# A change to a kernel

A Trainium2 kernel in raw Bass. Each change is traced through the code before it is run; then its result is given, and at the end why.

## The inputs

From the reference program:

~~~python
D_MODEL = 1024
BATCH = 1
SEQ = 2048
DEPTH = 2
DEC_BATCH = 8
DEC_SEQ = 8
PAST_LEN = 8192
PAGE_SIZE = 128
ATTN_HEADS = 8
KV_HEADS = 2
HEAD_DIM = 64
Q_PER_KV = ATTN_HEADS // KV_HEADS
ATTN_WIDTH = ATTN_HEADS * HEAD_DIM
KV_WIDTH = KV_HEADS * HEAD_DIM
WINDOW = 128
ROPE_THETA = 10000.0
HG_HEADS = 4
HG_DK = 128
HG_DV = 128
HG_KW = HG_HEADS * HG_DK
HG_VW = HG_HEADS * HG_DV
HG_CHUNK = 64
MIX_WIDTH = ATTN_WIDTH + HG_VW
IN_COLS = 2 * ATTN_WIDTH + 2 * KV_WIDTH + 2 * HG_KW + 2 * HG_VW
PLE_DIM = 256
DN_ALPHA = (2 * DEPTH) ** 0.25
DN_BETA = (8 * DEPTH) ** -0.25
NORM_EPS = 1e-5
NEG_INF = -1e30
kernel_name = 'hymba_swa_sink_hgrn2_deepnorm_decode_step'
_drawn_inputs = setup_inputs
def setup_inputs(seed: int = 0) -> dict:
    key = jax.random.key(seed)
    ks = jax.random.split(key, 20)
    cache_w = min(WINDOW, PAST_LEN)
    f32 = jnp.float32
    col_scale = jnp.concatenate([
        jnp.ones((ATTN_WIDTH + KV_WIDTH,), f32),
        jnp.full((KV_WIDTH,), DN_BETA, f32),
        jnp.ones((ATTN_WIDTH + 2 * HG_KW,), f32),
        jnp.full((HG_VW,), DN_BETA, f32),
        jnp.ones((HG_VW,), f32)])
    w_in = jax.random.normal(ks[7], (DEPTH, D_MODEL, IN_COLS), f32) * D_MODEL ** -0.5 * col_scale
    return {
        'x_prompt': jax.random.normal(ks[0], (BATCH, SEQ, D_MODEL), f32),
        'x_sample': jax.random.normal(ks[1], (DEC_BATCH, DEC_SEQ, D_MODEL), f32),
        'cache_k_win': jax.random.normal(ks[2], (DEPTH, DEC_BATCH, cache_w, KV_HEADS, HEAD_DIM), f32),
        'cache_v_win': jax.random.normal(ks[3], (DEPTH, DEC_BATCH, cache_w, KV_HEADS, HEAD_DIM), f32),
        'state_hgrn': 0.3 * jax.random.normal(ks[4], (DEPTH, DEC_BATCH, HG_HEADS, HG_DK, HG_DV), f32),
        'p_prompt': jax.random.normal(ks[5], (DEPTH, BATCH, SEQ, PLE_DIM), f32),
        'p_sample': jax.random.normal(ks[6], (DEPTH, DEC_BATCH, DEC_SEQ, PLE_DIM), f32),
        'w_in': w_in,
        'attn_sinks': 0.5 * jax.random.normal(ks[8], (DEPTH, ATTN_HEADS), f32),
        'attn_norm_g': 1.0 + 0.02 * jax.random.normal(ks[9], (DEPTH, ATTN_WIDTH), f32),
        'hg_lb_logits': 0.5 * jax.random.normal(ks[10], (DEPTH, HG_KW), f32),
        'hg_norm_g': 1.0 + 0.02 * jax.random.normal(ks[11], (DEPTH, HG_VW), f32),
        'w_out': jax.random.normal(ks[12], (DEPTH, MIX_WIDTH, D_MODEL), f32) * MIX_WIDTH ** -0.5 * DN_BETA,
        'ln_g': 1.0 + 0.02 * jax.random.normal(ks[13], (DEPTH, D_MODEL), f32),
        'ln_b': 0.02 * jax.random.normal(ks[14], (DEPTH, D_MODEL), f32),
        'w_ple_proj': jax.random.normal(ks[15], (DEPTH, PLE_DIM, D_MODEL), f32) * PLE_DIM ** -0.5,
        'w_ple_gate': jax.random.normal(ks[16], (DEPTH, D_MODEL, D_MODEL), f32) * D_MODEL ** -0.5,
    }
def setup_inputs(seed=0):
    import zlib
    import numpy as np
    out = dict(_drawn_inputs(seed))
    spreads = {}
    factors = {'attn_sinks': 8.0, 'attn_norm_g': 8.0, 'hg_norm_g': 8.0}
    for name, (base, spread) in spreads.items():
        noise = np.random.default_rng([zlib.crc32(name.encode()), seed]).standard_normal(out[name].shape)
        drawn = base * np.exp(spread * noise) if base else spread * noise
        out[name] = __import__('jax').numpy.asarray(drawn.astype(out[name].dtype))
    for name, factor in factors.items():
        out[name] = (out[name] * factor).astype(out[name].dtype)
    return out
~~~

## The kernel

This version passes the check below. Parts that the changes do not touch are left out, as marked.

~~~python
from contextlib import ExitStack
import numpy as np
import concourse.bass as bass
from concourse import mybir
F32 = mybir.dt.float32
F32R = mybir.dt.float32r
BF16 = mybir.dt.bfloat16
I32 = mybir.dt.int32
ALU = mybir.AluOpType
ACT = mybir.ActivationFunctionType
AX = mybir.AxisListType
P = 128
DEPTH = 2
D = 1024
KC = D // P
SEQ = 2048
DEC_BATCH, DEC_SEQ = 8, 8
DEC = DEC_BATCH * DEC_SEQ
NT = SEQ // P + 1
# ... lines 20 to 23 left out
AW, KVW = HEADS * HD, KV * HD
QK = AW + KVW
WIN = 128
GH, DK = 4, 128
GW = GH * DK
# ... lines 29 to 31 left out
PC = PLE // P
# ... lines 33 to 38 left out
NEAR = 32
# ... lines 40 to 43 left out
PARTS = 2 * KC + PC
# ... lines 45 to 59 left out
    def __init__(self, sem, begun=0):
        self.sem, self.begun = sem, begun
    def at(self, value):
        return self.sem, value + self.begun
def following_phase(S, counts):
    return {n: Signal(signal.sem, signal.begun + counts.get(n, 0)) for n, signal in S.items()}
def wait(eng, signal, value):
    if not isinstance(value, int) or value > 0:
        eng.wait_ge(*signal.at(value))
# ... lines 69 to 74 stand in the diff
    return (n - 1) % NT if isinstance(n, int) else n - 1
def semaphores(nc, ctx, names):
    return {n: Signal(ctx.enter_context(nc.semaphore(n))) for n in names.split()}
def split_products(pe, out, xh, xl, wh, wl, chunks, first, last):
    for c in chunks:
        for a, b in ((xh, wh), (xh, wl), (xl, wh)):
            mm = pe.matmul(out, a[:, c, :], b[:, c, :], start=(first and c == chunks[0] and a is xh and b is wh),
                           stop=(last and c == chunks[-1] and a is xl))
# ... lines 83 to 88 stand in the diff
    **counted(NT - 1, "attnT_done summed ssq_ps"),
    **counted(KV * NT, "max_done nmax_done sinkd_done exp_done den_done rden_done pT_ps"),
    **counted(KV * (NT - 1), "folded divided unfolded"),
    **counted(1, "normed pT_act pT_dve pnT_sb kcT_ps kcT_sb zeroed sink_done"),
    "w_high": KC + PARTS, "w_split": KC + PARTS, "part_in": 16 * PARTS, "part_st": 32 * PARTS, "gains_in": 16, "masks_done": 2, "tables_in": 3 * 16, "rotation_in": 3 * 16, "kc_in": 16, "vn_in": 16 * (1 + DEC_BATCH),
    "win_st": 16 * (2 + 2 * DEC_BATCH + 3), "regrouped": 16 * 17, "mix_st0": 64 * (PAIRS + 1), "mix_st1": 64 * PAIRS,
    "x_in0": 16 * (PAIRS + 1), "x_in1": 16 * PAIRS}
# ... lines 96 to 105 stand in the diff
    **counted(NT, "h_high h_low gate_ps tanh_done ple_ps blend y_done"),
    **counted(16 * NT, "m_in row_in p_in"), "ln_in": 32, "y_st0": 16 * (PAIRS + 1), "y_st1": 16 * PAIRS,
    "yT_sb": NT, "yT_st": 64 * NT,
    "hT_ps": 3, "h_turned": NT - 3, "h_moved": 256 * (NT - 3)}
class Weights:
    def __init__(self, nc, name, chunks, cols, arrived, counts, rows, gain=lambda c: None, beside=(), apart=0):
# ... lines 112 to 114 left out
        if apart:
            self.sections = []
            with ExitStack() as space:
                for k, size in enumerate((apart, chunks - apart)):
                    shape = [P, size, cols]
                    with nc.sbuf_tensor(f"{name}_whole{k}", shape, F32) as whole:
# ... lines 121 to 124 left out
        with nc.sbuf_tensor(name + "_whole", shape, F32) as self.whole:
            pass
        with ExitStack() as space:
            self.low = space.enter_context(nc.sbuf_tensor(name + "_low", shape, F32R))
            self.high = space.enter_context(nc.sbuf_tensor(name + "_high", shape, F32R))
            self.beside = {n: space.enter_context(nc.sbuf_tensor(name + "_" + n, shape, dt)) for n, shape, dt in beside}
    def of(self, c):
# ... lines 132 to 138 left out
    def load_part(self, sp, dram, layer, c, part):
        _, low, high = self.of(c)
        to = (high, low)[part]
        sp.dma_start(to.bitcast(F32), dram["w_parts"][layer, part, c]).then_inc(self.arrived[c], 16)
# ... lines 143 to 148 left out
    def load(self, sp, dram, layer, first, last):
        for c in range(first, last):
            sp.dma_start(self.of(c)[0], self.rows(dram, layer, c)).then_inc(self.arrived[c], 16)
    def round(self, act, S, layer, c):
        act.wait_ge(self.arrived[c], self.counts(c, layer))
        whole, _, high = self.of(c)
        act.activation(high, whole, ACT.Copy,
                       scale=1.0 if self.gain(c) is None else self.gain(c)).then_inc(S["w_high"].sem, 1)
# ... lines 157 to 168 left out
def by_quarters(columns):
    return columns.rearrange("p (j q t) -> p q j t", j=4, q=4)
# ... lines 171 to 174 left out
class RecurrenceLead:
# ... lines 176 to 178 left out
        self.raw = raw
        self.layer, self.dram, self.S, self.weights = layer, dram, S, weights
# ... lines 181 to 185 left out
        S = self.S
# ... lines 187 to 189 left out
        S = self.S
# ... lines 191 to 197 left out
    def split_low(self, eng, n):
        S = self.S
        eng.wait_ge(*S["x_high"].at(n + 1))
        if n == 0:
            for q in range(4):
                part = eng.tensor_tensor(quarter(self.xl[0][:, :, :], q), strided(self.raw[0][:, :, :], q),
                                         quarter(self.xh[0][:, :, :].bitcast(F32), q), ALU.subtract)
        else:
            part = eng.tensor_tensor(self.xl[n][:, :, :], self.raw[n][:, :, :], self.xh[n][:, :, :].bitcast(F32), ALU.subtract)
        part.then_inc(S["x_split"].sem, 1)
    def project_high(self, pe, whats, c):
        S, w = self.S, self.weights
# ... lines 210 to 217 left out
        S, w = self.S, self.weights
# ... lines 219 to 223 left out
class OutputLead:
    def __init__(self, nc, layer, dram, S, weights, second):
        with nc.psum_tensor(f"o{layer}_MX", [P, D], F32) as self.MX, nc.psum_tensor(f"o{layer}_HT", [P, D], F32) as self.HT:
            pass
        with ExitStack() as space:
            def sb(name, shape, dt=F32):
                return space.enter_context(nc.sbuf_tensor(f"o{layer}_" + name, shape, dt))
            self.mraw = sb("mraw", [P, KC, P])
            mh, ml = (sb(f"{n}0", [P, KC, P], F32R) for n in ("mh", "ml"))
            self.hh = sb("hh", [P, KC, P], F32R)
            with nc.sbuf_tensor(f"o{layer}_hT", [P, KC, P], F32) as self.hT:
# ... lines 235 to 239 left out
            self.xrow, self.ln_g, self.ln_b = sb("xrow", [P, D]), sb("ln_g", [P, D]), sb("ln_b", [P, D])
            self.mh, self.ml = ([a, sb(f"{n}1", [P, KC, P], F32R)] for n, a in (("mh", mh), ("ml", ml)))
            self.hb = [sb(f"hb{k}", [P, D]) for k in range(2)]
            self.th = sb("th", [P, D])
            sb("gates", [P, 640])
            self.praw, self.ph, self.pl = sb("praw", [P, PC, P]), sb("ph", [P, PC, P], F32R), sb("pl", [P, PC, P], F32R)
        self.layer, self.dram, self.S, self.weights = layer, dram, S, weights
# ... lines 247 to 253 stand in the diff
        sp.dma_start(self.praw[:, :, :], self.dram["pT"][self.layer, token_tile(0)]).then_inc(self.S["p_in"].sem, 16)
    def load_norm(self, sp):
        for to, name in ((self.ln_g, "ln_g"), (self.ln_b, "ln_b")):
            sp.dma_start(to[:, :], self.dram[name][self.layer].partition_broadcast(P)).then_inc(self.S["ln_in"].sem, 16)
    def split_high(self, act, n):
        act.wait_ge(*self.S["m_in"].at(16 * n + 16))
        wait(act, self.S["mix_ps"], n - 1)
        act.activation(self.high[n % 2][:, :, :], self.raw[n % 2][:, :, :], ACT.Copy).then_inc(self.S["m_high"].sem, 1)
# ... lines 262 to 266 left out
    def split_p_high(self, act):
        act.wait_ge(*self.S["p_in"].at(16))
        act.activation(self.ph[:, :, :], self.praw[:, :, :], ACT.Copy).then_inc(self.S["p_high"].sem, 1)
# ... lines 270 to 274 left out
        S, w = self.S, self.weights
# ... lines 276 to 284 left out
class AttentionLead:
    def __init__(self, nc, layer, dram, S, weights):
        with nc.sbuf_tensor(f"a{layer}_ahead_of_tables", [P, TABLES_AT], F32):
# ... lines 288 to 290 left out
        self.layer, self.dram, self.S, self.weights = layer, dram, S, weights
# ... lines 292 to 294 left out
    def load_tables(self, sp):
        for to, n in zip(self.tables, ("cos", "sin", "nsin")):
            sp.dma_start(to[:, :, :], self.dram[n][:, :, :]).then_inc(self.S["rotation_in"].sem, 16)
# ... lines 298 to 320 left out
def attention_phase(nc, block, layer, C, dram, S, weights, following, lead, given, prior, parts, tables):
    wh, wl = weights.high, weights.low
    with ExitStack() as ctx:
        def sb(name, shape, dt=F32):
            return ctx.enter_context(nc.sbuf_tensor(f"a{layer}_" + name, shape, dt))
        def ps(name, cols):
            return ctx.enter_context(nc.psum_tensor(f"a{layer}_" + name, [P, cols], F32))
# ... lines 328 to 336 left out
        attnT, squared, per_row = sb("attnT", [P, 4, P]), sb("squared", [P, 4, P]), sb("per_row", [P, P])
        u = sb("u", [P, AW])
        ones = sb("ones", [P, 1])
        ssq, ms, rstd = sb("ssq", [P, 1]), sb("ms", [P, 1]), sb("rstd", [P, 1])
        gate = [sb(f"gate{k}", [P, AW]) for k in range(2)]
        mixT = [sb(f"mixT{k}", [P, 4, P]) for k in range(2)]
# ... lines 343 to 363 left out
        own, before = slice(P, 2 * P), slice(0, P)
        part, part_high, part_low = (weights.beside[n] for n in ("part", "part_high", "part_low"))
        @block.sync
        def _(sp):
            def load_part(c):
                sp.dma_start(part[:, :], parts(dram, layer, c)).then_inc(S["part_in"].sem, 16)
            def exchange_part(c):
                sp.wait_ge(*S["w_split"].at(KC + c + 1))
                for i, of in enumerate((part_high, part_low)):
                    sp.dma_start(dram["w_parts"][layer, i, c], of[:, :].bitcast(F32)).then_inc(S["part_st"].sem, 16)
                if c + 1 < PARTS:
                    load_part(c + 1)
            def load_x(j, k):
                n = 2 * j + k
                wait(sp, S["x_split"], n - 1)
                sp.dma_start(xraw[k][:, :, :], dram["xT0" if layer == 0 else "xT1"][token_tile(n)])\
                        .then_inc((S["x_in0"], S["x_in1"])[k].sem, 16)
            def store_mix(j, k):
                n = 2 * j + k
                sp.wait_ge(*S["uT_out"].at(n + 1))
# ... lines 384 to 390 stand in the diff
                weights.load(sp, dram, 0, 0, KC)
                sp.dma_start(kc[:, :, :], dram["cache_k"][layer].rearrange("b w d -> w b d")).then_inc(S["kc_in"].sem, 16)
                for to, table in ((cos, dram["cos"]), (sin, dram["sin"]), (nsin, dram["nsin"])):
                    sp.dma_start(to[:, :, :], table[:, :, :]).then_inc(S["rotation_in"].sem, 16)
            for to, table in ((behind, dram["masks"][:, 1, 0:P]), (ahead, dram["masks"][:, 2, 0:P]),
                              (dec_rows, dram["masks"][:, 3, :])):
                sp.dma_start(to[:, :], table).then_inc(S["tables_in"].sem, 16)
# ... lines 398 to 412 left out
            sp.wait_ge(*S["normed"].at(1))
            for c in range(4):
                for g in range(4):
                    b = 4 * (c % 2) + g
                    to = dram["regroup"][b * DEC_SEQ:(b + 1) * DEC_SEQ, (c // 2) * 256:(c // 2 + 1) * 256]
                    sp.dma_start(to.rearrange("t (h d) -> h t d", h=4), so[32 * g:32 * g + 32, c, :])\
# ... lines 419 to 421 left out
            if layer > 0:
                sp.wait_ge(*prior["yT_st"].at(64 * NT))
# ... lines 424 to 430 stand in the diff
                load_x(j + 1, 1)
# ... lines 432 to 454 left out
            sp.wait_ge(*S["mix_st0"].at(64 * (PAIRS + 1)))
            sp.wait_ge(*S["mix_st1"].at(64 * PAIRS))
            sp.wait_ge(*S["part_st"].at(32 * PARTS))
        @block.gpsimd
        def _(pool):
# ... lines 460 to 472 left out
            def root(j, k):
                n = 2 * j + k
                wait(pool, S["scaled"], n)
                pool.wait_ge(*S["ms_done"].at(n + 1))
                pool.tensor_tensor(rstd[:, :], ms[:, :], C["neg_half"][:, 0:1], ALU.pow).then_inc(S["rstd_done"].sem, 1)
# ... lines 478 to 505 left out
        def _(act):
# ... lines 507 to 556 left out
            def copy_attnT(j, k):
# ... lines 558 to 560 left out
                for r in (0, 64):
                    copy = act.activation(attnT[:, :, r:r + 64], valued[r // 64][:, :, r:r + 64], ACT.Copy)
# ... lines 563 to 566 left out
                square.then_inc(S["squared"].sem, 1)
# ... lines 568 to 612 left out
                           accum_out=ssq[:, :]).then_inc(S["squared"].sem, 1)
            copy_v(1, 0)
            act.wait_ge(*S["gT_ps"].at(1))
            act.activation(mixT[0][:, :, :], T[:, :], ACT.Copy).then_inc(S["uT_out"].sem, 1)
# ... lines 617 to 725 left out
                    .then_inc(S["ms_done"].sem, 1)
# ... lines 727 to 741 left out
                    .then_inc(S["uT_out"].sem, 1)
# ... lines 743 to 766 left out
                side = dve.scalar_tensor_tensor(out=sides[rows, i, :], in0=ahead[rows, :], scalar=0.0, in1=C["ident"][rows, :],
                                                op0=ALU.is_ge, op1=ALU.add)
# ... lines 769 to 788 left out
                              rden[:, 0:4].unsqueeze(2).to_broadcast([P, 4, HD]), ALU.mult).then_inc(S["normed"].sem, 1)
# ... lines 790 to 794 left out
            dve.tensor_scalar(ms[:, :], ssq[:, :], 4.0 / AW, 4.0 * EPS, ALU.mult, ALU.add).then_inc(S["ms_done"].sem, 1)
# ... lines 796 to 843 left out
        def _(pe):
# ... lines 845 to 944 left out
            for c in range(4):
# ... lines 946 to 949 left out
                for g in range(4):
                    b = 4 * bh + g
                    q = q_dec[rows, b, :, :].rearrange("p h t -> p (h t)")
                    to = scores[32 * g:32 * g + 32, c, :]
# ... lines 954 to 1042 left out
def recurrence_phase(nc, block, layer, C, dram, S, weights, following, first_part, lead, given, prior):
    wh, wl = weights.high, weights.low
    with ExitStack() as ctx:
        def sb(name, shape, dt=F32):
            return ctx.enter_context(nc.sbuf_tensor(f"r{layer}_" + name, shape, dt))
        def ps(name, cols):
            return ctx.enter_context(nc.psum_tensor(f"r{layer}_" + name, [P, cols], F32))
# ... lines 1050 to 1054 left out
        mixT = u[:, :].rearrange("p (g t) -> p g t", g=GH)
        qG, kh, khT = sb("qG", [P, GH, P]), sb("kh", [P, GH, P]), sb("khT", [P, GW])
        decay, dec_s = sb("decay", [P, GH]), sb("dec_s", [P, GH, DEC_BATCH])
        ssq, ms, rstd = sb("ssq", [P, GH]), sb("ms", [P, GH]), sb("rstd", [P, GH])
# ... lines 1059 to 1065 left out
        gate = [sb(f"gate{k}", [P, GW]) for k in range(2)]
# ... lines 1067 to 1072 left out
        O, M = ps("O", 512), ps("M", 512)
# ... lines 1074 to 1079 left out
        def first(n):
            return isinstance(n, int) and n == 0
# ... lines 1082 to 1092 left out
        def _(sp):
            def load_x(n):
                wait(sp, S["x_split"], n)
# ... lines 1096 to 1102 stand in the diff
            def load_again(b, k):
                sp.wait_ge(*S["sd_read"].at(DEC_BATCH))
# ... lines 1105 to 1114 left out
            sp.wait_ge(*prior["mix_st0"].at(64 * (PAIRS + 1)))
            sp.wait_ge(*prior["mix_st1"].at(64 * PAIRS))
# ... lines 1117 to 1134 left out
                store_mix(n)
            sp.wait_ge(*S["x_split"].at(NT))
# ... lines 1137 to 1143 stand in the diff
            lead.load_m(sp, 1)
            sp.wait_ge(*S["low_read"].at(1))
# ... lines 1146 to 1149 left out
            sp.wait_ge(*S["qf_ps"].at(NT))
            sp.wait_ge(*S["sum_done"].at(NT))
# ... lines 1152 to 1158 stand in the diff
            following.load_part(sp, dram, layer, 2 * KC + 1, 1)
            store_mix(NT - 2)
            sp.wait_ge(*S["gate_done"].at(NT))
            lead.load_norm(sp)
            sp.wait_ge(*S["state_done"].at(NT))
            sp.dma_start(dram["sp"][layer].rearrange("h k v -> k h v"), state[:, :, :]).then_inc(sd_st[0].sem, 16)
# ... lines 1165 to 1169 left out
        def _(pool):
# ... lines 1171 to 1183 left out
            def tile(n, levels):
# ... lines 1185 to 1190 left out
                pool.tensor_tensor(qG[:, :, :], qG[:, :, :], qT[:, :, :], ALU.mult).then_inc(S["ends_prod"].sem, 1)
# ... lines 1192 to 1195 left out
            def root(n):
                wait(pool, S["u_done"], n)
                wait_apart(pool, S["passed"], S["squared"], n + 1)
                pool.tensor_scalar(ms[:, :], ssq[:, :], 1.0 / DK, EPS, ALU.mult, ALU.add).then_inc(S["ms_done"].sem, 1)
                pool.wait_ge(*S["ms_done"].at(n + 1))
                pool.tensor_tensor(rstd[:, :], ms[:, :], C["neg_half"][:, 0:GH], ALU.pow).then_inc(S["rstd_done"].sem, 1)
# ... lines 1202 to 1206 left out
            pool.wait_ge(*prior["mix_st0"].at(64 * (PAIRS + 1)))
            pool.wait_ge(*prior["mix_st1"].at(64 * PAIRS))
# ... lines 1209 to 1239 left out
        def _(act):
            def split_high(n, k):
                wait(act, S["x_in0"], 16 * n)
                wait(act, S["z_v"], n - 1)
                act.activation(xh[k][:, :, :], xraw[:, :, :], ACT.Copy).then_inc(S["x_high"].sem, 1)
            def copy_z(n):
                act.wait_ge(*S["z_f"].at(n + 1))
                wait(act, S["qf_ps"], n)
                act.activation(zqf[:, :, :], Z[:, 0:1024], ACT.Copy).then_inc(S["zqf_sb"].sem, 1)
            def copy_v(n):
                act.wait_ge(*S["z_v"].at(n + 1))
                wait(act, S["update_ps"], n)
                act.activation((v_dec if first(n) else v)[:, :], banks["v"], ACT.Copy).then_inc(S["v_copied"].sem, 1)
            def front_log(n):
# ... lines 1254 to 1262 left out
                wait(act, S["diag_ps"], n)
                act.activation(qT[:, :, :], O[:, :] if first(n) else banks["q"], ACT.Copy).then_inc(S["qT_sb"].sem, 1)
# ... lines 1265 to 1272 left out
                act.activation(kT[:, :, :], kT[:, :, :], ACT.Exp).then_inc(S["k_exp"].sem, 1)
            def middle(n, levels, after=lambda l: None):
# ... lines 1275 to 1282 stand in the diff
                if first(n):
                    for j in range(2):
                        act.activation(dec_s[:, :, 4 * j:4 * j + 4], G[:, :, DEC_SEQ * j + DEC_SEQ - 1::32], ACT.Exp)
                else:
                    wait(act, S["state_done"], n)
# ... lines 1288 to 1290 left out
            def gather(n):
# ... lines 1292 to 1294 left out
                op.then_inc(S["A_done"].sem, 1)
            def copy_khT(n):
                act.wait_ge(*S["khT_ps"].at(n + 1))
                wait(act, S["update_ps"], n)
                act.activation((khT_dec if first(n) else khT)[:, :], M[:, :], ACT.Copy).then_inc(S["khT_sb"].sem, 1)
            def squares(n):
                act.wait_ge(*S["o_done"].at(n + 1))
                wait(act, S["ms_done"], n)
                for g in range(GH):
                    c = slice(g * DK, (g + 1) * DK)
                    sq = act.activation(kh[:, g, :], O[:, c], ACT.Square, accum_out=ssq[:, g:g + 1])
# ... lines 1306 to 1317 stand in the diff
            act.preload_act_table_set("natural_log_exp_and_others")
# ... lines 1319 to 1332 left out
            act.wait_ge(*S["o_done"].at(1))
# ... lines 1334 to 1362 left out
            lead.split_high(act, 2)
# ... lines 1364 to 1370 stand in the diff
                dve.wait_ge(*S["act_ln"].at(n + 1))
# ... lines 1372 to 1378 left out
                wait(dve, S["diag_ps"], n)
# ... lines 1380 to 1403 left out
            def silu(n, k):
                dve.wait_ge(*S["sig_done"].at(n + 1))
                dve.tensor_tensor(gate[k][:, :], lsig[:, 1, :], banks["g"], ALU.mult).then_inc(S["gate_done"].sem, 1)
            def sub_level(n, l, h):
                first, second = halves(flat(G), h)
# ... lines 1409 to 1412 left out
                dve.tensor_tensor(to2, second, mid, ALU.subtract).then_inc(S["level_sub"].sem, 1)
# ... lines 1414 to 1429 left out
            def take_near(n, levels):
                dve.wait_ge(*S["level_took"].at(passed(n) + len(levels)))
                wait_apart(dve, S["passed"], S["diag_ps"], n + 1)
                dve.copy_predicated(near[:, :, :], C["diagonal"][:, :].unsqueeze(1).to_broadcast([P, GH, NEAR]),
                                    M[:, 0:GH * NEAR].rearrange("p (g t) -> p g t", g=GH)).then_inc(S["near_done"].sem, 1)
            def middle(n, k, levels, after=lambda l: None, sample=None):
                second = isinstance(n, int) and n == 1
# ... lines 1437 to 1440 left out
                for l, h in enumerate(levels):
                    sub_level(n, l, h)
                    after(l)
                    if l == 0 and not first(n):
                        if second:
                            dve.wait_ge(*S["o_done"].at(1))
                        silu(n, k)
                    if l == 1 and not first(n):
                        if not second:
                            new_state(n - 1)
                        gated(n - 1, 1 - k)
                        if sample is not None:
# ... lines 1453 to 1458 stand in the diff
                if first(n):
                    g8 = flat(G).rearrange("p (b t) -> p b t", t=DEC_SEQ)
                    dve.tensor_tensor(flat(kh).rearrange("p (b t) -> p b t", t=DEC_SEQ),
                                      g8[:, :, DEC_SEQ - 1:DEC_SEQ].to_broadcast([P, GW // DEC_SEQ, DEC_SEQ]), g8,
                                      ALU.subtract).then_inc(S["khx_done"].sem, 1)
                else:
                    wait(dve, S["khT_ps"], n)
                    dve.tensor_tensor(kh[:, :, :], G[:, :, P - 1:P].to_broadcast([P, GH, P]), G[:, :, :],
# ... lines 1467 to 1470 left out
            def new_state(n):
                dve.wait_ge(*S["update_ps"].at(n + 1))
                for g in range(GH):
                    op = dve.scalar_tensor_tensor(out=state[:, g, :], in0=state[:, g, :], scalar=decay[:, g:g + 1],
# ... lines 1475 to 1487 stand in the diff
                    .then_inc(S["rows_done"].sem, 1)
            def new_dec(b, k):
                dve.wait_ge(*S["sd_mm"].at(b + 1))
                dve.wait_ge(*sd_in[k].at(16 * (2 + b // 2 + 1)))
                for g in range(GH):
                    op = dve.scalar_tensor_tensor(out=s_dec[k][:, g, :], in0=s_dec[k][:, g, :],
                                                  scalar=dec_s[:, g, b:b + 1], in1=LV[1][:, g * DK:(g + 1) * DK],
                                                  op0=ALU.mult, op1=ALU.add)
# ... lines 1496 to 1511 left out
            dve.sem_inc(S["state_done"].sem, 1)
# ... lines 1513 to 1524 left out
            step(n - 1, 1)
# ... lines 1526 to 1531 stand in the diff
            used = {"q": S["qT_sb"], "f": S["kx_done"], "v": S["v_copied"], "g": S["gate_done"]}
            def project(n, k, what, first=0, last=KC):
                if first == 0:
                    pe.wait_ge(*S["x_split"].at(n + 1))
                    pe.wait_ge(*S["x_high"].at(n + 1))
                    if what == "q" and isinstance(n, int) and n == 1:
# ... lines 1538 to 1560 left out
            def transpose_qf(n):
                pe.wait_ge(*S["zqf_sb"].at(n + 1))
                to = O if first(n) else banks["q"]
                for g in range(GH):
                    pe.transpose(fT[:, g, :], zqf[:, 1, g * P:(g + 1) * P], C["ident"][:, :])
                for g in range(GH):
                    t = pe.transpose(to[:, g * P:(g + 1) * P], zqf[:, 0, g * P:(g + 1) * P], C["ident"][:, :])
                t.then_inc(S["qf_ps"].sem, 1)
# ... lines 1569 to 1575 stand in the diff
                if sample is not None:
                    pe.wait_ge(*S["sd_done"].at(sample + 1))
# ... lines 1578 to 1580 left out
                for g in range(GH):
                    if h >= NEAR:
                        for r in range(0, P, NEAR):
                            block, q = r // (2 * h), slice(r // (2 * h) * h, r // (2 * h) * h + h)
                            if r % (2 * h) < h:
                                mm = pe.matmul(to[r:r + NEAR, g * h:g * h + h],
                                               kE[i][:, g * P + r:g * P + r + NEAR], qE[i][:, g, q], start=True, stop=True)
                    else:
                        for r in range(0, P, NEAR):
                            mm = pe.matmul(to[r:r + NEAR, g * 16:g * 16 + 16], kE[i][:, g * P + r:g * P + r + NEAR],
# ... lines 1591 to 1597 stand in the diff
                                       start=True, stop=True)
                mm.then_inc(S["diag_ps"].sem, 1)
            def transpose_kh(n):
                pe.wait_ge(*S["ends_prod"].at(n + 1))
                pe.wait_ge(*S["near_done"].at(n + 1))
                for g in range(GH):
                    t = pe.transpose(M[:, g * P:(g + 1) * P], kh[:, g, :], C["ident"][:, :])
                t.then_inc(S["khT_ps"].sem, 1)
            def output_and_update(n):
                pe.wait_ge(*S["v_copied"].at(n + 1))
                wait(pe, S["state_done"], n)
                wait(pe, S["u_done"], n)
                pe.wait_ge(*S["A_done"].at(n + 1))
# ... lines 1611 to 1614 left out
                mm.then_inc(S["o_done"].sem, 1)
                pe.wait_ge(*S["khT_sb"].at(n + 1))
# ... lines 1617 to 1619 left out
                mm.then_inc(S["update_ps"].sem, 1)
# ... lines 1621 to 1628 left out
            def step(n, k, sample=None):
                second = isinstance(n, int) and n == 1
                later = (n + 1, 1 - k)
                project(*later, "q")
                if sample is not None:
                    add_sample(n, sample)
                project(*later, "f", 0, 4)
                level(n, 0, LEVELS[0])
# ... lines 1637 to 1643 stand in the diff
                transpose_qf(n + 1)
                project(*later, "g", 4, 6)
# ... lines 1646 to 1656 left out
            def sample_states(late_ones):
# ... lines 1658 to 1673 left out
                if late_ones:
                    mm.then_inc(S["o_done"].sem, 1)
                    pe.wait_ge(*S["o_done"].at(1))
                    pe.sem_inc(S["update_ps"].sem, 1)
# ... lines 1678 to 1689 left out
            pe.wait_ge(*S["A_done"].at(1))
# ... lines 1691 to 1708 left out
            project_high(*later, "q", 0, 2)
            level(n - 1, 0, LEVELS[0])
# ... lines 1711 to 1717 stand in the diff
            project_high(*later, "g", 0, 2)
            level(n - 1, 4, LEVELS[4])
# ... lines 1720 to 1729 left out
            pe.wait_ge(*S["kx_done"].at(NT))
            for c in range(6):
# ... lines 1732 to 1738 stand in the diff
            level(n, 3, LEVELS[3])
            for c in range(3):
# ... lines 1741 to 1748 left out
            transpose_kh(n)
            lead.mix(pe, 1, 4)
# ... lines 1751 to 1757 stand in the diff
        def ps(name):
            return ctx.enter_context(nc.psum_tensor(f"o{layer}_" + name, [P, D], F32))
        first = first_part
        mraw, mh, ml, praw, ph, pl, xrow, hb = first.mraw, first.mh, first.ml, first.praw, first.ph, first.pl, first.xrow, first.hb
# ... lines 1762 to 1764 left out
        def by_tensor(n):
            return isinstance(n, int) and n in TURNED
        stats, mv, rstd, ve = first.stats, first.mv, first.rstd, first.ve
# ... lines 1768 to 1770 left out
        stored = (S["y_st0"], S["y_st1"])
        @block.sync
# ... lines 1773 to 1779 stand in the diff
            def load_p(n):
                wait(sp, S["p_split"], n)
                sp.dma_start(praw[:, :, :], dram["pT"][layer, token_tile(n)]).then_inc(S["p_in"].sem, 16)
            def store_y(n, k):
                sp.wait_ge(*S["y_done"].at(n + 1))
                sp.dma_start(dram["y_all"][token_tile(n)], hb[k][:, :]).then_inc(stored[k].sem, 16)
            def store_yT(n):
# ... lines 1787 to 1789 left out
                to = dram["xT1"][token_tile(n)].rearrange("(q r) c t -> r c q t", q=4)
# ... lines 1791 to 1926 left out
        def _(dve):
            def add_row(n, k, mixed=MX):
# ... lines 1929 to 1932 left out
                wait(dve, stored[k], 16 * (n // 2) if isinstance(n, int) else 8 * (n - k))
                dve.scalar_tensor_tensor(out=hb[k][:, :], in0=xrow[:, :], scalar=ALPHA, in1=mixed[:, :],
                                         op0=ALU.mult, op1=ALU.add).then_inc(S["summed"].sem, 1)
            def norm(n, k):
# ... lines 1937 to 1943 left out
                if isinstance(n, int) and n == 0:
                    dve.wait_ge(*S["ln_in"].at(32))
                dve.scalar_tensor_tensor(out=hb[k][:, :], in0=hb[k][:, :], scalar=mv[:, 0:1], in1=ln_g[:, :],
                                         op0=ALU.subtract, op1=ALU.mult).then_inc(S["scaled"].sem, 1)
# ... lines 1948 to 1954 stand in the diff
            def low_h(n):
# ... lines 1956 to 1961 left out
            def embed(n, k):
                dve.wait_ge(*S["tanh_done"].at(n + 1))
                dve.wait_ge(*S["ple_ps"].at(n + 1))
                dve.scalar_tensor_tensor(out=th[:, :], in0=th[:, :], scalar=1.0, in1=PL[:, :], op0=ALU.add,
                                         op1=ALU.mult).then_inc(S["blend"].sem, 1)
# ... lines 1967 to 1969 left out
                dve.scalar_tensor_tensor(out=hb[k][:, :], in0=th[:, :], scalar=0.5, in1=hb[k][:, :],
                                         op0=ALU.mult, op1=ALU.add).then_inc(S["y_done"].sem, 1)
# ... lines 1972 to 2014 left out
        def _(pe):
# ... lines 2016 to 2041 left out
            def gate(n):
# ... lines 2043 to 2090 left out
class Constants:
    def __init__(self, C, dram, S, sb):
        self.C, self.dram, self.S = C, dram, S
        self.logits, self.top, self.e = sb("logits", [P, DEPTH, GH]), sb("c_top", [P, GH]), sb("c_e", [P, DEPTH, GH])
        self.total, self.inverse, self.lb = sb("total", [P, GH]), sb("inverse", [P, GH]), sb("lb", [P, GH])
        self.rest, self.first = sb("rest", [P, GH]), sb("first", [P, GH])
# ... lines 2097 to 2099 left out
        C, dram, S = self.C, self.dram, self.S
        act.dma_start(C["ident"][:, :], dram["ident"][:, :]).then_inc(S["const_in"].sem, 16)
# ... lines 2102 to 2104 left out
        C, dram, S = self.C, self.dram, self.S
# ... lines 2106 to 2117 left out
    def prepare(self, dve):
        C = self.C
# ... lines 2120 to 2127 left out
    def exponents(self, act):
        act.wait_ge(*self.S["const_dve"].at(3 + (DEPTH - 1) + DEPTH))
# ... lines 2130 to 2132 left out
        e, total, first, lb, rest = self.e, self.total, self.first, self.lb, self.rest
# ... lines 2134 to 2148 left out
    def logarithms(self, act):
        act.wait_ge(*self.S["const_dve"].at(3 + (DEPTH - 1) + DEPTH + 1 + (DEPTH - 1) + 3 + 2 * (DEPTH - 1) + 5 * DEPTH))
        act.activation(self.C["log_bounds"][:, :, :, :], self.bounds[:, :, :, :], ACT.Ln).then_inc(self.S["const_exp"].sem, 1)
    def excluded(self, dve):
        dve.wait_ge(*self.S["const_exp"].at(2))
        for i in range(DEPTH):
            to = self.C["log_bounds"][:, i, 0, :]
            self.op(dve, dve.tensor_tensor(to, to, self.none[:, i, :], ALU.add))
def program(nc, dram):
    with ExitStack() as ctx:
        def sb(name, shape, dt=F32):
            return ctx.enter_context(nc.sbuf_tensor(name, shape, dt))
        S = semaphores(nc, ctx, SEMAPHORES)
        C = dict(
            ident=sb("ident", [P, P]), identb=sb("identb", [P, P], BF16), diagonal=sb("diagonal", [P, NEAR], I32),
            near=sb("near", [P, len(NEAR_LEVELS), NEAR // 2], I32), batch_rows=sb("batch_rows", [P, DEC_BATCH]),
            sinks=sb("sinks", [P, DEPTH, HEADS + 4]), neg_half=sb("neg_half", [P, GH]),
# ... lines 2166 to 2172 stand in the diff
        def output_rows(dram, layer, c):
            if c < KC:
# ... lines 2175 to 2179 left out
        part_tiles = [("part", [P, D], F32), ("part_high", [P, D], F32R), ("part_low", [P, D], F32R)]
# ... lines 2181 to 2186 left out
        with ExitStack() as space:
            space.enter_context(nc.sbuf_tensor("w_rec_and_xh", [P, 2 * KC * R_COLS + 2 * KC * P], F32))
            raw = [space.enter_context(nc.sbuf_tensor(f"w_rec_raw{k}", [P, KC, P], F32)) for k in range(2)]
        output = Weights(nc, "w_out", 2 * KC + PC, D, arrived, count(3), output_rows,
                         apart=KC)
        second = (raw[1], recurrence.beside["xh1"], recurrence.beside["xl1"])
        sb("weights_space", [P, 2 * (2 * KC + PC) * D])
        S = following_phase(S, {"gains_in": 12 * 16})
        S_out, tables = S, None
        with nc.Block() as block:
            for layer in range(DEPTH):
                S_rec = following_phase(S, ATTENTION_COUNTS)
                prior, S_out = S_out, following_phase(S_rec, RECURRENCE_COUNTS)
# ... lines 2200 to 2229 left out
    return dict(ident=np.eye(P, dtype=np.float32), diagonal=np.eye(P, dtype=np.int32), cos=cos, sin=sin, nsin=-sin, masks=masks, levels=levels,
                batch_rows=batch_rows)
def layout(x_prompt, x_sample, cache_k_win, cache_v_win, state_hgrn, p_prompt, p_sample, w_in, attn_sinks,
           attn_norm_g, hg_lb_logits, hg_norm_g, w_out, ln_g, ln_b, w_ple_proj, w_ple_gate):
    def tiles(prompt, sample):
        lead, cols = prompt.shape[:-2], prompt.shape[-1]
# ... lines 2236 to 2280 left out
~~~

## The check

Each version is built for the chip and then run in the instruction-level simulator with its race detector on. The run must end, and the outputs must be finite and agree with the reference within bounds. A version can fail by a data race, a semaphore race, a deadlock, NaN or inf, wrong values, a read of memory that it has not written, or a refusal by the build. The simulator fills memory that was never written with NaN and refuses most reads of bytes that still belong to an earlier tile. The race detector takes semaphore waits and drains, with what follows from them, as order. Queue order serves between TensorE's matmuls and transposes, except in the row-tile case below; on another engine it does not order a compute instruction's write after an earlier compute instruction's read, whatever the distance. It also counts as data races, when nothing orders them, two engines on one PSUM bank and 32-partition quadrant, reads included; two matmuls from different row tiles of one tiling mode into one bank and quadrant; and two Pool instructions in which different Q7 cores both read or both write the same 16 partitions, the cores being counted from each operand's start partition. A wait on an engine's compute instruction covers its earlier compute instructions. Most reads of SBUF or PSUM bytes last written under another tensor's name are refused, padding included.

## Change 1, to the kernel above

~~~diff
--- before.py
+++ after.py
@@ -69,6 +69,8 @@
 def wait_apart(eng, passed, signal, value):
     eng.wait_ge(*signal.at(value))
     eng.sem_inc(passed.sem, 1)
+def by_half(tile):
+    return tile[:, :, :].rearrange("p (h c) t -> p h (c t)", h=2)
 def tile_of(n):
     return n if isinstance(n, int) else n.with_bounds(max_val=min(n.max_val, NT - 1))
 def token_tile(n):
@@ -83,6 +85,8 @@
     return mm
 def counted(value, names):
     return {n: value for n in names.split()}
+def mix_stores(tiles):
+    return 64 * tiles - 48
 ATTENTION_COUNTS = {
     **counted(NT, "x_split x_high z_kv z_q z_g rope_mul rope_sum v_copied v_moved qkT_ps qkT_sb scores_done pv_done squared"),
     **counted(NT, "ms_done rstd_done scaled gate_done tanh_done gT_ps uT_out"),
@@ -96,10 +100,10 @@
 RECURRENCE_COUNTS = {
     **counted(NT, "x_split x_high z_q z_f z_g z_v zqf_sb qf_ps act_abs act_exp act_ln qT_sb lsig_done kx_done bounds_done gap_done"),
     **counted(NT, "gap_exp gap_ln logf_done sum_done sig_done gate_done k_exp v_copied khx_done ends_exp ends_prod near_done"),
-    **counted(NT, "A_done khT_ps khT_sb diag_ps o_done update_ps squared ms_done rstd_done normed u_done uT_ps uT_out state_done"),
+    **counted(NT, "A_done khT_ps khT_sb diag_ps o_done update_ps squared ms_done rstd_done normed u_done uT_out state_done"),
     **counted(len(LEVELS) * (NT - 1) + len(DEC_LEVELS), "level_sub level_exp level_prod level_mm level_took"),
     **counted(DEC_BATCH, "rows_done sd_mm sd_done sd_read"), **counted(1, "dec_sum late_done low_read"), "zeroed": 3,
-    **counted(96, "sd_in0 sd_in1"), **counted(32, "sd_in2 sd_in3"), "sd_st0": 80, "sd_st1": 64, "mix_st2": 16 * NT,
+    **counted(96, "sd_in0 sd_in1"), **counted(32, "sd_in2 sd_in3"), "sd_st0": 80, "sd_st1": 64, "mix_st2": mix_stores(NT), "uT_ps": 1,
     "x_in0": 16 * (NT - 1), "x_in1": 16, "w_high": KC, "w_split": KC}
 OUTPUT_COUNTS = {
     **counted(NT, "m_high m_split mix_ps p_high p_split summed stats_done var_done ve_done rstd_done scaled h_done hT_ps"),
@@ -247,7 +251,7 @@
         raw1, high1, low1 = second
         self.raw, self.high, self.low = (self.mraw, raw1), (mh, high1), (ml, low1)
     def load_m(self, sp, n):
-        sp.dma_start(self.raw[n][:, :, :], self.dram["mixT"][token_tile(n)]).then_inc(self.S["m_in"].sem, 16)
+        sp.dma_start(by_half(self.raw[n]), self.dram["mixed"][token_tile(n)].rearrange("h p c t -> p h (c t)")).then_inc(self.S["m_in"].sem, 16)
     def load_row(self, sp):
         sp.dma_start(self.xrow[:, :], self.dram["x_rows" if self.layer == 0 else "y_all"][token_tile(0)]).then_inc(self.S["row_in"].sem, 16)
     def load_p(self, sp):
@@ -384,7 +388,7 @@
                 for s in range(KV):
                     for e in range(2):
                         of, to = slice(HD * s, HD * s + HD), slice(HD * e, HD * e + HD)
-                        sp.dma_start(dram["mixT"][n - 1, to, 2 * s:2 * s + 2, :], mixT[k][of, e::2, :])\
+                        sp.dma_start(dram["mixed"][n - 1, 0, to, 2 * s:2 * s + 2, :], mixT[k][of, e::2, :])\
                             .then_inc((S["mix_st0"], S["mix_st1"])[k].sem, 16)
             if layer == 0:
                 load_x(0, 0)
@@ -424,7 +428,7 @@
             load_x(2, 0)
             sp.wait_ge(*S["uT_out"].at(1))
             for c in range(4):
-                sp.dma_start(dram["mixT"][NT - 1, :, c, :], mixT[0][:, c, :]).then_inc(S["mix_st0"].sem, 16)
+                sp.dma_start(dram["mixed"][NT - 1, 0, :, c, :], mixT[0][:, c, :]).then_inc(S["mix_st0"].sem, 16)
             sp.dma_start(C["gains"][:, 0:KC, 0], dram["gains"][layer]).then_inc(S["gains_in"].sem, 16)
             load_part(0)
             for j in range(1, PAIRS - 1):
@@ -1096,7 +1100,14 @@
                 sp.dma_start(xraw[:, :, :], dram["xT0" if layer == 0 else "xT1"][token_tile(n)]).then_inc(S["x_in0"].sem, 16)
             def store_mix(n):
                 sp.wait_ge(*S["uT_out"].at(n + 1))
-                sp.dma_start(dram["mixT"][token_tile(n), :, GH:2 * GH, :], mixT[:, :, :]).then_inc(S["mix_st2"].sem, 16)
+                if first(n):
+                    sp.dma_start(dram["mixed"][token_tile(n), 1], mixT[:, :, :]).then_inc(S["mix_st2"].sem, 16)
+                    return
+                to = dram["mixed"][token_tile(n), 1].rearrange("(q r) c t -> r c q t", q=4)
+                of = gate[1][:, :].rearrange("p (g t) -> p g t", g=GH) if isinstance(n, int) and n == NT - 1 else mixT
+                for i in range(0, P, 32):
+                    sp.dma_start(to[:, :, :, i:i + 32], of[i:i + 32, :, :].rearrange("r c (q t) -> r c q t", q=4))\
+                        .then_inc(S["mix_st2"].sem, 16)
             def load_state(b):
                 sp.dma_start(read[b][:, :, :], dram["state"][layer, b].rearrange("h k v -> k h v"))\
                     .then_inc(sd_in[b % 4].sem, 16)
@@ -1137,7 +1148,7 @@
             for k in range(2):
                 sp.wait_ge(*sd_st[k].at(64))
             sp.wait_ge(*S["gains_in"].at(0))
-            sp.wait_ge(*S["mix_st2"].at(16 * (NT - 3)))
+            sp.wait_ge(*S["mix_st2"].at(mix_stores(NT - 3)))
             lead.load_m(sp, 0)
             sp.wait_ge(*S["z_v"].at(NT - 1))
             sp.wait_ge(*lead.S["m_in"].at(16))
@@ -1152,7 +1163,7 @@
             lead.load_row(sp)
             lead.load_p(sp)
             sp.wait_ge(*lead.S["m_split"].at(1))
-            sp.dma_start(lead.mraw[:, :, :], lead.dram["mixT"][token_tile(2)]).then_inc(lead.S["m_in"].sem, 16)
+            sp.dma_start(by_half(lead.mraw), lead.dram["mixed"][token_tile(2)].rearrange("h p c t -> p h (c t)")).then_inc(lead.S["m_in"].sem, 16)
             following.load_parts(sp, dram, layer, KC + 2, 2 * KC - 1)
             following.load_part(sp, dram, layer, 2 * KC - 1, 1)
             following.load_parts(sp, dram, layer, 2 * KC, 2 * KC + 1)
@@ -1275,8 +1286,8 @@
                 for l, h in enumerate(levels):
                     act.wait_ge(*S["level_sub"].at(passed(n) + l + 1))
                     act.activation(E[l % 2][:, :], E[l % 2][:, :], ACT.Exp).then_inc(S["level_exp"].sem, 1)
-                    if l == 5:
-                        copy_uT(n - 1)
+                    if l == 5 and isinstance(n, int) and n == 1:
+                        copy_uT(0)
                     after(l)
                 act.wait_ge(*S["khx_done"].at(n + 1))
                 wait(act, S["o_done"], n)
@@ -1306,12 +1317,9 @@
                 sq.then_inc(S["squared"].sem, 1)
             def copy_uT(n):
                 act.wait_ge(*S["uT_ps"].at(n + 1))
-                if first(n):
-                    for g in range(GH):
-                        copy = act.activation(by_quarters(mixT[:, g, :]),
-                                              M[:, g * P:(g + 1) * P].rearrange("p (q j t) -> p q j t", q=4, j=4), ACT.Copy)
-                else:
-                    copy = act.activation(mixT[:, :, :], M[:, :], ACT.Copy)
+                for g in range(GH):
+                    copy = act.activation(by_quarters(mixT[:, g, :]),
+                                          M[:, g * P:(g + 1) * P].rearrange("p (q j t) -> p q j t", q=4, j=4), ACT.Copy)
                 copy.then_inc(S["uT_out"].sem, 1)
             if layer == 0:
                 given.logarithms(act)
@@ -1364,7 +1372,6 @@
             gather(n)
             copy_khT(n)
             squares(n)
-            copy_uT(n)
         @block.vector
         def _(dve):
             def front(n, k):
@@ -1453,6 +1460,8 @@
                             new_dec(sample, 1 - k)
                     if l == 0:
                         wait(dve, S["o_done"], n)
+                    if l == 5 and not second:
+                        turn_u(n - 1, 1 - k)
                     if l >= 3 and l % 2:
                         for taken in (l - 3, l - 2):
                             take_level(n, taken, levels[taken], l - 1)
@@ -1475,13 +1484,18 @@
                                                   in1=M[:, g * DK:(g + 1) * DK], op0=ALU.mult, op1=ALU.add)
                 op.then_inc(S["state_done"].sem, 1)
             def gated(n, k):
+                dve.wait_ge(*S["squared"].at(n + 1))
+                dve.tensor_tensor(gate[k][:, :], O[:, :], gate[k][:, :], ALU.mult).then_inc(S["normed"].sem, 1)
                 dve.wait_ge(*S["rstd_done"].at(n + 1))
-                wait(dve, S["mix_st2"], 16 * n)
-                dve.tensor_tensor(u[:, :].rearrange("p (g d) -> p g d", g=GH), O[:, :].rearrange("p (g d) -> p g d", g=GH),
-                                  rstd[:, :].unsqueeze(2).to_broadcast([P, GH, DK]), ALU.mult)\
-                    .then_inc(S["normed"].sem, 1)
                 dve.wait_ge(*S["normed"].at(n + 1))
-                dve.tensor_tensor(u[:, :], u[:, :], gate[k][:, :], ALU.mult).then_inc(S["u_done"].sem, 1)
+                of_heads = gate[k][:, :].rearrange("p (g d) -> p g d", g=GH)
+                dve.tensor_tensor(of_heads, of_heads, rstd[:, :].unsqueeze(2).to_broadcast([P, GH, DK]), ALU.mult)\
+                    .then_inc(S["u_done"].sem, 1)
+            def turn_u(n, k, to=u):
+                dve.wait_ge(*S["u_done"].at(n + 1))
+                if to is u:
+                    wait(dve, S["mix_st2"], mix_stores(n))
+                dve.transpose(to[:, :], gate[k][:, :]).then_inc(S["uT_out"].sem, 1)
             def sample_rows(b):
                 wait(dve, S["sd_mm"], b)
                 dve.tensor_scalar(rows[:, :], khT_dec[:, :], C["batch_rows"][:, b:b + 1], None, ALU.mult)\
@@ -1526,6 +1540,7 @@
             middle(n, 0, LEVELS)
             new_state(n)
             gated(n, 0)
+            turn_u(n, 0, gate[1])
         @block.tensor
         def _(pe):
             sem = {"q": S["z_q"], "f": S["z_f"], "v": S["z_v"], "g": S["z_g"]}
@@ -1569,7 +1584,7 @@
             def transpose_u(n):
                 pe.wait_ge(*S["u_done"].at(n + 1))
                 for g in range(GH):
-                    t = pe.transpose(M[:, g * P:(g + 1) * P], u[:, g * P:(g + 1) * P], C["ident"][:, :])
+                    t = pe.transpose(M[:, g * P:(g + 1) * P], gate[0][:, g * P:(g + 1) * P], C["ident"][:, :])
                 t.then_inc(S["uT_ps"].sem, 1)
             def level(n, l, h, sample=None):
                 i, at, to = l % 2, passed(n) + l, level_bank(l)
@@ -1591,7 +1606,9 @@
                                            qE[i][:, g, r // 2:r // 2 + 16], start=True, stop=True)
                 mm.then_inc(S["level_mm"].sem, 1)
             def diagonal(n):
-                wait(pe, S["uT_out"], n)
+                if isinstance(n, int) and n == 1:
+                    pe.wait_ge(*S["uT_out"].at(1))
+                wait(pe, S["state_done"], n)
                 for g in range(GH):
                     for r in range(0, P, NEAR):
                         mm = pe.matmul(M[r:r + NEAR, g * NEAR:(g + 1) * NEAR], kT[:, g, r:r + NEAR], qT[:, g, r:r + NEAR],
@@ -1637,7 +1654,8 @@
                 level(n, 1, LEVELS[1])
                 project(*later, "f", 4, KC)
                 project(*later, "g", 0, 2)
-                transpose_u(n - 1)
+                if second:
+                    transpose_u(0)
                 level(n, 2, LEVELS[2], sample)
                 level(n, 3, LEVELS[3])
                 project(*later, "g", 2, 4)
@@ -1711,7 +1729,6 @@
             level(n - 1, 1, LEVELS[1])
             project_high(*later, "q", 2, KC)
             project_high(*later, "f", 0, 3)
-            transpose_u(n - 2)
             level(n - 1, 2, LEVELS[2])
             level(n - 1, 3, LEVELS[3])
             project_high(*later, "f", 3, KC)
@@ -1732,7 +1749,6 @@
                 lead.mix(pe, 0, c)
             level(n, 0, LEVELS[0])
             level(n, 1, LEVELS[1])
-            transpose_u(n - 1)
             lead.mix(pe, 0, 6)
             lead.mix(pe, 0, 7)
             level(n, 2, LEVELS[2])
@@ -1751,7 +1767,6 @@
             output_and_update(n)
             for c in range(5, KC):
                 lead.mix(pe, 1, c)
-            transpose_u(n)
 def output_phase(nc, block, layer, C, dram, S, weights, lead, first_part, prior):
     more = layer < DEPTH - 1
     with ExitStack() as ctx:
@@ -1773,7 +1788,7 @@
         def _(sp):
             def load_m(n):
                 wait(sp, S["m_split"], n)
-                sp.dma_start(mraw[:, :, :], dram["mixT"][token_tile(tile_of(n))]).then_inc(S["m_in"].sem, 16)
+                sp.dma_start(by_half(mraw), dram["mixed"][token_tile(tile_of(n))].rearrange("h p c t -> p h (c t)")).then_inc(S["m_in"].sem, 16)
             def load_row(n):
                 wait(sp, S["summed"], n)
                 sp.dma_start(xrow[:, :], dram["x_rows" if layer == 0 else "y_all"][token_tile(n)]).then_inc(S["row_in"].sem, 16)
@@ -1948,7 +1963,7 @@
                 dve.wait_ge(*S["rstd_done"].at(n + 1))
                 wait_apart(dve, S["passed"], S["scaled"], n + 1)
                 if isinstance(n, int) and n == 0:
-                    dve.wait_ge(*prior["mix_st2"].at(16 * NT))
+                    dve.wait_ge(*prior["mix_st2"].at(mix_stores(NT)))
                     dve.wait_ge(*prior["sd_st0"].at(80))
                 dve.scalar_tensor_tensor(out=hb[k][:, :], in0=hb[k][:, :], scalar=rstd[:, 0:1], in1=ln_b[:, :],
                                          op0=ALU.mult, op1=ALU.add).then_inc(S["h_done"].sem, 1)
@@ -2166,7 +2181,8 @@
             log_bounds=sb("log_bounds", [P, DEPTH, 2, GH]), log_lb=sb("log_lb", [P, GH]),
             log_rest=sb("log_rest", [P, GH]), gains=sb("gains", [P, PARTS, 1]))
         given = Constants(C, dram, S, sb)
-        dram = {**dram, "w_parts": nc.dram_tensor("dram_w_parts", (DEPTH, 2, PARTS, P, D), F32, kind="Internal").ap()}
+        dram = {**dram, "mixed": nc.dram_tensor("dram_mixed", (NT, 2, P, GH, P), F32, kind="Internal").ap(),
+                "w_parts": nc.dram_tensor("dram_w_parts", (DEPTH, 2, PARTS, P, D), F32, kind="Internal").ap()}
         arrived = [ctx.enter_context(nc.semaphore(f"w_arrived{c}")) for c in range(2 * KC + PC)]
         def count(phase):
             return lambda c, layer: (layer * 64 + (16, 32, 64)[phase - 1]) if c < KC else (layer * 32 + 32)
~~~

### Trace

1. Hunks in order.
- `by_half` views an 8-chunk tile as p, h=2, (c t).
- `mix_stores(t)=64t-48`.
- Recurrence counts: `uT_ps` becomes 1 and `mix_st2` becomes mix_stores(17).
- `load_m` reads `mixed`; the attention stores go to half 0.
- Recurrence `store_mix`: one DMA for tile 0, four for the others, the last from `gate[1]`.
- The SP wait becomes mix_stores(14); the third lead load reads `mixed`.
- ACT: `copy_uT` only for tile 0, in the middle of tile 1; the tail copy goes.
- DVE: `turn_u` at l==5 and at the tail; `gated` reordered in place in `gate[k]`, and its `mix_st2` wait moves.
- PE: `transpose_u` only for tile 0, from `gate[0]`; `diagonal` waits on `state_done`; three tail transposes go.
- Output: `load_m` view, and the `mix_st2` total before `h_done`.
- A new Internal DRAM tensor [17,2,128,4,128].

2. Does the count function fit? Tile 0 gives 16 and each later tile 4*16=64. After t tiles the sum is 16+64(t-1)=64t-48: t=1 gives 16, t=2 gives 80, t=14 gives 848, t=17 gives 1040. `turn_u(n)` waits for mix_stores(n), which is tiles 0..n-1. All three users of the total call the same function, and `following_phase` advances by it. The counts agree.

3. Does the block transpose meet the store's addresses? The Trainium skill's VectorE page says that the transpose gives independent 32x32 blocks. `gate[k]` is token by (g, feature). After it, u[32a+i, 128g+32q+j] = value[token 32a+j, head g, feature 32q+i]. The store with i=32a takes `of[i:i+32]` as r, c, q, t, that is token i+t, head c, feature 32q+r. The target is `"(q r) c t -> r c q t"` sliced `i:i+32` on t, so feature 32q+r, head c, token i+t. They match for i=0, 32, 64, 96. Partitions are stepped by dim 0 alone on the SBUF side, and `store_yT` uses the same DRAM view.

4. Tile 0: PE transposes `gate[0]` into M; ACT copies with `by_quarters`, which was the old `first(n)` arm. The store is `mixed[16, 1]` from `mixT`, shape [128,4,128]. The values are those of before.

5. Half views: `mixed[tile]` h p c t becomes p h (c t). Chunk 4h+c of the loaded tile is half h, head c. Attention wrote chunks 0..3 to half 0 and recurrence wrote old chunks 4..7 to half 1. Every byte of a tile is written: attention pairs cover to, 2s:2s+2 for both e and s, and the decode tile covers c 0..3.

6. Are the values of `gated` right? O*gate, then *rstd per head, equals the old O*rstd*gate up to rounding. The first op reads `gate[k]`, which `silu` wrote on DVE one tile earlier. `take_near` of that tile waited on `level_took` increments issued after `silu`, so the read is ordered. ACT's reads of O in `squares` are closed by `wait_ge(squared, n+1)` before DVE touches the bank. The second op waits on `rstd_done` and `normed`. At most one PSUM input is used.

7. Who overwrites `gate[k]` afterwards? `silu(n,k)` follows `turn_u(n-2,k)`, which sits at l==5 of tile n-1. `take_near(n-1)` waits for all `level_took`, including the takes issued after `turn_u` in that l==5 trip; a wait on those covers it. For `gate[0]` read by PE for tile 0: ACT waits `uT_ps`, increments `uT_out`; `diagonal(1)` waits for 1; DVE waits `diag_ps` 2; `silu(2,0)` comes later. Tail: `turn_u(16,0,gate[1])` waits `u_done` 17, an increment after `turn_u(15,1)`, so the overwrite of `gate[1]` has its read finished.

8. `uT_out` now has two incrementing engines. Could the wait for 1 be met by DVE? DVE's first is `turn_u(1)` in tile 2, after `diag_ps` 2, which follows PE's wait for `uT_out` 1. It also waits `mix_st2` 16, and that store waits for `uT_out` 1. The increments are ordered. Total: 1 + 16 = 17 = NT.

9. `diagonal(n)` writes M. The last M users before it are the update matmuls and `new_state(n-1)`, closed by the new `state_done` wait for n; ACT's khT copy was before the update by `khT_sb`. For n=1 the value 1 comes from `dve.sem_inc(state_done)`, and M was last read by `copy_uT(0)`, closed by `uT_out` 1. Deadlock? `new_state(n-1)` sits at l==1 and needs only `update_ps` n, from the previous tile. No cycle.

10. SP against DVE: `turn_u(n)` waits for the same set of stores that old `gated(n)` did, later in the order. Near the end, `turn_u(15)` needs stores 0..14; the old `gated(15)` needed them earlier. `turn_u(16)` needs none. No new cycle. For the wait of 848, stores of tile 14 cannot add to it before tile 13's are complete, since `turn_u(14)` waits for 848 itself. Stores 15 and 16 can overlap, and only the full total is waited for after them.

11. Removed PE waits on `u_done`: `output_and_update(n)` keeps `wait(pe, S["u_done"], n)` for O. `level(n,2,sample)` keeps `sd_done`. At the tail, PE loses `u_done` 17 before the output phase. Its writes to the banks of O and M could then meet DVE's reads in `gated(16)` and `new_state(16)`. The PE lines of the output phase are left out. In the old order ACT read M in `copy_uT(16)` after the last transpose, so a write to M's bank there already needed an ACT-side wait such as `uT_out` NT. That value now comes from `turn_u(16)`, after both reads. A bank of O alone is not settled by printed lines.

12. `gate[1]` is now read by DMA past the phase's end. `sb("gates", [P, 640])` keeps a region free between `th` and `praw`. Loads such as `load_row` start at `sum_done` 17, before `gated(15)` reads `gate[1]`, so they could not lie over it in passing code. Writes after `h_done` are behind mix_stores(17). `hb[0]` is written before that wait; its exact offset against `gate[1]` is not printed, but the reserved region speaks against an overlap.

13. `u` for tile 0 is now written by ACT, as a whole, later than DVE's former write. Tiles 1 and on overwrite it behind `mix_st2`. `copy_uT` at l==5 fires only for int n 1; the decode levels never reached l==5, or the old line would have copied tile -1.

14. Weighing: layout, counts, semaphore order and hazards close on printed lines. The riskiest new access is the DMA read of `gate[1]` after the phase's end, with the output phase's PSUM writes beside it; the first is closed by `mix_stores(NT)` and the reserved `gates`. If anything fails it is most likely a data race there. The forecast is a pass.

Verdict before the run: it passes the check (chance of passing: 74 in 100).

### Result

The version passed the check.

## Why change 1 passed

A near version failed with a data race:

~~~text
PsumBankConflict: PSUM bank conflict (core 0): DVE READ(r0_O) and the earlier Activation READ(r0_O) both use PSUM bank 6, partitions 0-31, and nothing orders them: the earlier instruction is Activation instruction #442 and engine DVE is only synchronized with Activation instructions through #435.
Prior Instruction I-3423 : ACT Activation out=[dt.float32@r0_kh_set+384:[[512, 128], [1, 128]], dt.float32@r0_ssq_set+3:[[4, 128], [1, 1]]] in=[dt.float32@r0_O_set+384:[[512, 128], [1, 128]], 0, 1, 0] func=ActivationFunctionType.Square  update:S[squared]++1
[cut]
~~~

From that version to this one:

~~~diff
--- before.py
+++ after.py
@@ -1485,5 +1485,5 @@
                 op.then_inc(S["state_done"].sem, 1)
             def gated(n, k):
-                dve.wait_ge(*S["o_done"].at(n + 1))
+                dve.wait_ge(*S["squared"].at(n + 1))
                 dve.tensor_tensor(gate[k][:, :], O[:, :], gate[k][:, :], ALU.mult).then_inc(S["normed"].sem, 1)
                 dve.wait_ge(*S["rstd_done"].at(n + 1))
~~~

The easiest place to break is the first line pair of `gated`. The passing kernel read O only after `dve.wait_ge(*S["rstd_done"].at(n + 1))`. Pool's `root` raises `rstd_done` after `wait_apart(pool, S["passed"], S["squared"], n + 1)`, so that wait also covered ACT's squares.

Change 1 moves the O read ahead of it, as `O * gate[k]`, and needs its own wait: `dve.wait_ge(*S["squared"].at(n + 1))`. `squares` raises `squared` on its last activation, so all four reads of O have finished.

The near version waited for `o_done`, which PE raises and which also releases ACT's `squares`. Both engines could then read the bank together. The message names ACT's I-3423, a Square over `r0_O_set+384` that updates `squared`, against a DVE read of `r0_O` in bank 6, partitions 0-31. The DVE instruction's id is cut, but the one line that differs is the wait in front of the product in `gated`, which reads O.

The deciding rule, two engines on one PSUM bank and quadrant with reads included, comes from the check's text and the message. The Trainium skill's PSUM page agrees, reporting `PSUM_COLLISION` for ScalarE-read with VectorE-read; neither version was run on a chip.

The new layout holds because four stores through `"(q r) c t -> r c q t"` put each 32x32 block in its place, which completes the full transpose.

The trace in hindsight. The forecast was right. Step 6 decided it: it names `wait_ge(squared, n+1)` as what keeps ACT's reads of O from DVE, exactly the line the near version lacked. Step 2 miscounts the users of the total: `mix_stores(NT)` is called in two printed places, the recurrence counts and the wait before `h_done`, not three. This changes nothing. The counts recompute: 64·14−48 = 848, 64·17−48 = 1040, and `uT_out` 1 + 16 = 17.

Step 11 on the output phase's first PE writes and step 12 on `hb[0]` against `gate[1]` rested on left-out lines; the pass settles both for the simulator. Step 13's claim that the decode levels never reach l==5 was inferred from the old `copy_uT(n - 1)` line, since `DEC_LEVELS` is not printed. Step 14 says that the hazards close on printed lines, which overstates it, since step 11 had left the bank of O open. Step 14 ranked the DMA read of `gate[1]` as the riskiest access; the near run shows the early read of O was at least as exposed.

To carry over. When a PSUM read is moved ahead of a wait, list every engine that wait covered indirectly, readers of the same bank included, and check that the new first wait still covers each one.
